# Moving the running sum of softplus tiles in the prompt stick-breaking attention from the Vector engine to GpSimd

A Trainium2 kernel in raw Bass, reviewed for correctness before it was run.

## The reference

~~~python
import math
import jax, jax.numpy as jnp
from jax import lax
import numpy as np
D_MODEL = 1024
BATCH = 1
SEQ = 2048
DEPTH = 1
DEC_BATCH = 8
DEC_SEQ = 4
PAST_LEN = 8192
PAGE_SIZE = 128
HEAD_DIM = 64
MIX_WIDTH = D_MODEL
N_HEADS_SB = (MIX_WIDTH // HEAD_DIM) // 2
N_HEADS_DIL = MIX_WIDTH // HEAD_DIM - N_HEADS_SB
W_SB = N_HEADS_SB * HEAD_DIM
W_DIL = N_HEADS_DIL * HEAD_DIM
DILATIONS = ((128, 1), (512, 4), (2048, 16))
W_MAX = max(w for w, _ in DILATIONS)
ROT_DIM = HEAD_DIM // 4
ROPE_THETA = 500000.0
Q_BLOCK = 128
PLE_DIM = 256
SB_BIAS_INIT = -8.0
EPS = 1e-6
kernel_name = "hymba_stickbreak_dilated_decoder_step"
def _rmsnorm(x, g):
    xf = x.astype(jnp.float32)
    out = xf * lax.rsqrt(jnp.mean(xf * xf, axis=-1, keepdims=True) + EPS)
    return (out * g.astype(jnp.float32)).astype(x.dtype)
def _rope(x, pos):
    half = ROT_DIM // 2
    inv = jnp.power(ROPE_THETA, -(jnp.arange(half, dtype=jnp.float32) * 2.0 / ROT_DIM))
    ang = pos.astype(jnp.float32)[:, None] * inv[None, :]
    cos = jnp.cos(ang)[:, None, :]
    sin = jnp.sin(ang)[:, None, :]
    xf = x.astype(jnp.float32)
    x1 = xf[..., :half]
    x2 = xf[..., half:ROT_DIM]
    out = jnp.concatenate([x1 * cos - x2 * sin, x2 * cos + x1 * sin, xf[..., ROT_DIM:]], axis=-1)
    return out.astype(x.dtype)
def _heads(t):
    return t.reshape(t.shape[:-1] + (-1, HEAD_DIM))
def _project(x, attn_norm, w_in):
    h = _rmsnorm(x, attn_norm)
    proj = jnp.einsum('bsd,de->bse', h, w_in)
    q_sb, k_sb, v_sb, z_sb, q_dl, k_dl, v_dl, z_dl = jnp.split(proj, 8, axis=-1)
    return (_heads(q_sb), _heads(k_sb), _heads(v_sb), z_sb,
            _heads(q_dl), _heads(k_dl), _heads(v_dl), z_dl)
def _stick_breaking(q, k, v, q_pos, k_pos, bias):
    z = jnp.einsum('bqhd,bkhd->bhqk', q, k).astype(jnp.float32) / math.sqrt(HEAD_DIM)
    z = z + bias.astype(jnp.float32)[None, :, None, None]
    mask = (k_pos[None, :] < q_pos[:, None])[None, None]
    log_1m = jnp.where(mask, jax.nn.log_sigmoid(-z), 0.0)
    rest = lax.cumsum(log_1m, axis=3, reverse=True) - log_1m
    a = jnp.where(mask, jnp.exp(jax.nn.log_sigmoid(z) + rest), 0.0)
    return jnp.einsum('bhqk,bkhd->bqhd', a.astype(v.dtype), v)
def _stick_breaking_prompt(q, k, v, bias):
    b, s, h, dh = q.shape
    nb = s // Q_BLOCK
    qb = q.reshape(b, nb, Q_BLOCK, h, dh).transpose(1, 0, 2, 3, 4)
    qpos = jnp.arange(s, dtype=jnp.int32).reshape(nb, Q_BLOCK)
    kpos = jnp.arange(s, dtype=jnp.int32)
    out = lax.map(lambda a: _stick_breaking(a[0], k, v, a[1], kpos, bias), (qb, qpos))
    return out.transpose(1, 0, 2, 3, 4).reshape(b, s, h, dh)
def _dilated_prompt(q, k, v, window, dil):
    b, s, h, dh = q.shape
    n_keys = window // dil
    blk = n_keys
    L = s // dil
    nb = -(-L // blk)
    pad = nb * blk - L
    def sub(t):
        t = t.reshape(b, L, dil, h, dh).transpose(0, 2, 1, 3, 4)
        t = jnp.pad(t, ((0, 0), (0, 0), (0, pad), (0, 0), (0, 0)))
        return t.reshape(b, dil, nb, blk, h, dh)
    def band(t):
        prev = jnp.pad(t, ((0, 0), (0, 0), (1, 0), (0, 0), (0, 0), (0, 0)))[:, :, :-1]
        return jnp.concatenate([prev, t], axis=3)
    qs = sub(q)
    kb = band(sub(k))
    vb = band(sub(v))
    sc = jnp.einsum('bgnqhd,bgnkhd->bgnhqk', qs, kb).astype(jnp.float32) / math.sqrt(HEAD_DIM)
    i = jnp.arange(blk)[:, None]
    j = jnp.arange(2 * blk)[None, :]
    dist = blk + i - j
    in_win = (dist >= 0) & (dist <= n_keys)
    mask = in_win[None] & ((jnp.arange(nb)[:, None, None] > 0) | (j[None] >= blk))
    sc = jnp.where(mask[None, None, :, None], sc, -jnp.inf)
    m = jnp.max(sc, axis=-1, keepdims=True)
    pw = jnp.exp(sc - m)
    l = jnp.sum(pw, axis=-1, keepdims=True)
    o = jnp.einsum('bgnhqk,bgnkhd->bgnqhd', (pw / l).astype(v.dtype), vb)
    lse = (m + jnp.log(l))[..., 0]
    o = o.reshape(b, dil, nb * blk, h, dh)[:, :, :L].transpose(0, 2, 1, 3, 4).reshape(b, s, h, dh)
    lse = lse.transpose(0, 1, 2, 4, 3).reshape(b, dil, nb * blk, h)[:, :, :L]
    lse = lse.transpose(0, 2, 1, 3).reshape(b, s, h)
    return o, lse
def _dilated_sample(q, k_all, v_all, window, dil, n_buf):
    n_keys = window // dil
    t = q.shape[1]
    idx = n_buf + jnp.arange(t)[:, None] - dil * jnp.arange(n_keys + 1)[None, :]
    valid = idx >= 0
    idx = jnp.maximum(idx, 0)
    kg = k_all[:, idx]
    vg = v_all[:, idx]
    sc = jnp.einsum('bqhd,bqjhd->bhqj', q, kg).astype(jnp.float32) / math.sqrt(HEAD_DIM)
    sc = jnp.where(valid[None, None], sc, -jnp.inf)
    m = jnp.max(sc, axis=-1, keepdims=True)
    pw = jnp.exp(sc - m)
    l = jnp.sum(pw, axis=-1, keepdims=True)
    o = jnp.einsum('bhqj,bqjhd->bqhd', (pw / l).astype(v_all.dtype), vg)
    lse = (m + jnp.log(l))[..., 0].transpose(0, 2, 1)
    return o, lse
def _combine(outs, lses):
    w = jax.nn.softmax(jnp.stack(lses, axis=0), axis=0)
    o = jnp.sum(w[..., None] * jnp.stack(outs, axis=0).astype(jnp.float32), axis=0)
    return o.astype(outs[0].dtype)
def _qk_norm_rope(q, k, pos, q_norm, k_norm):
    return _rope(_rmsnorm(q, q_norm), pos), _rope(_rmsnorm(k, k_norm), pos)
def _merge(x, o_sb, z_sb, o_dl, z_dl, p, out_norm_sb, out_norm_dil, w_out, w_ple, w_ple_gate):
    b, s = x.shape[0], x.shape[1]
    y_sb = _rmsnorm(o_sb.reshape(b, s, W_SB), out_norm_sb) * jax.nn.silu(z_sb)
    y_dl = _rmsnorm(o_dl.reshape(b, s, W_DIL), out_norm_dil) * jax.nn.silu(z_dl)
    x = x + jnp.einsum('bse,ed->bsd', jnp.concatenate([y_sb, y_dl], axis=-1), w_out)
    gate = jax.nn.sigmoid(jnp.einsum('bsd,de->bse', x, w_ple_gate))
    return x + gate * jnp.einsum('bsp,pd->bsd', p, w_ple)
def setup_inputs(seed: int = 0) -> dict:
    key = jax.random.key(seed)
    ks = jax.random.split(key, 24)
    f32 = jnp.float32
    n_pages = PAST_LEN // PAGE_SIZE
    n_used = DEC_BATCH * n_pages
    n_phys = n_used + max(1, n_used // 4)
    n_buf = min(W_MAX, PAST_LEN)
    nrm = lambda k, shp, sc=1.0: jax.random.normal(k, shp, f32) * sc
    page_table = jax.random.permutation(ks[0], n_phys)[:n_used].reshape(DEC_BATCH, n_pages).astype(jnp.int32)
    return {
        "x_prompt": nrm(ks[1], (BATCH, SEQ, D_MODEL)),
        "x_sample": nrm(ks[2], (DEC_BATCH, DEC_SEQ, D_MODEL)),
        "cache_k_sb": nrm(ks[3], (DEPTH, n_phys, PAGE_SIZE, N_HEADS_SB, HEAD_DIM)),
        "cache_v_sb": nrm(ks[4], (DEPTH, n_phys, PAGE_SIZE, N_HEADS_SB, HEAD_DIM)),
        "cache_k_win": nrm(ks[5], (DEPTH, DEC_BATCH, n_buf, N_HEADS_DIL, HEAD_DIM)),
        "cache_v_win": nrm(ks[6], (DEPTH, DEC_BATCH, n_buf, N_HEADS_DIL, HEAD_DIM)),
        "page_table": page_table,
        "p_prompt": nrm(ks[7], (DEPTH, BATCH, SEQ, PLE_DIM)),
        "p_sample": nrm(ks[8], (DEPTH, DEC_BATCH, DEC_SEQ, PLE_DIM)),
        "attn_norm": 1.0 + nrm(ks[9], (DEPTH, D_MODEL), 0.02),
        "w_in": nrm(ks[10], (DEPTH, D_MODEL, 4 * MIX_WIDTH), D_MODEL ** -0.5),
        "sb_bias": SB_BIAS_INIT + nrm(ks[18], (DEPTH, N_HEADS_SB), 0.1),
        "q_norm_dil": 1.0 + nrm(ks[11], (DEPTH, HEAD_DIM), 0.02),
        "k_norm_dil": 1.0 + nrm(ks[12], (DEPTH, HEAD_DIM), 0.02),
        "out_norm_sb": 1.0 + nrm(ks[13], (DEPTH, W_SB), 0.02),
        "out_norm_dil": 1.0 + nrm(ks[14], (DEPTH, W_DIL), 0.02),
        "w_out": nrm(ks[15], (DEPTH, MIX_WIDTH, D_MODEL), MIX_WIDTH ** -0.5),
        "w_ple": nrm(ks[16], (DEPTH, PLE_DIM, D_MODEL), PLE_DIM ** -0.5),
        "w_ple_gate": nrm(ks[17], (DEPTH, D_MODEL, D_MODEL), D_MODEL ** -0.5),
    }
def reference(x_prompt, x_sample, cache_k_sb, cache_v_sb, cache_k_win, cache_v_win, page_table,
              p_prompt, p_sample, attn_norm, w_in, sb_bias, q_norm_dil, k_norm_dil, out_norm_sb,
              out_norm_dil, w_out, w_ple, w_ple_gate):
    seq = x_prompt.shape[1]
    dec_b, dec_s = x_sample.shape[0], x_sample.shape[1]
    n_pages = page_table.shape[1]
    past = n_pages * cache_k_sb.shape[2]
    pos_p = jnp.arange(seq, dtype=jnp.int32)
    pos_s = past + jnp.arange(dec_s, dtype=jnp.int32)
    kpos_s = jnp.arange(past + dec_s, dtype=jnp.int32)
    wp = min(W_MAX, seq)
    xp, xs = x_prompt, x_sample
    ksb_p, vsb_p, ksb_s, vsb_s = [], [], [], []
    kw_p, vw_p, kw_s, vw_s = [], [], [], []
    for i in range(DEPTH):
        qa, ka, va, za, qb, kb, vb, zb = _project(xp, attn_norm[i], w_in[i])
        o_sb = _stick_breaking_prompt(qa, ka, va, sb_bias[i])
        qb, kb = _qk_norm_rope(qb, kb, pos_p, q_norm_dil[i], k_norm_dil[i])
        outs, lses = [], []
        for (win, dil) in DILATIONS:
            o, l = _dilated_prompt(qb, kb, vb, win, dil)
            outs.append(o)
            lses.append(l)
        o_dl = _combine(outs, lses)
        xp = _merge(xp, o_sb, za, o_dl, zb, p_prompt[i], out_norm_sb[i], out_norm_dil[i],
                    w_out[i], w_ple[i], w_ple_gate[i])
        ksb_p.append(ka)
        vsb_p.append(va)
        kw_p.append(kb[:, seq - wp:])
        vw_p.append(vb[:, seq - wp:])
        qa, ka, va, za, qb, kb, vb, zb = _project(xs, attn_norm[i], w_in[i])
        k_past = cache_k_sb[i][page_table].reshape(dec_b, past, N_HEADS_SB, HEAD_DIM)
        v_past = cache_v_sb[i][page_table].reshape(dec_b, past, N_HEADS_SB, HEAD_DIM)
        k_all = jnp.concatenate([k_past.astype(ka.dtype), ka], axis=1)
        v_all = jnp.concatenate([v_past.astype(va.dtype), va], axis=1)
        o_sb = _stick_breaking(qa, k_all, v_all, pos_s, kpos_s, sb_bias[i])
        qb, kb = _qk_norm_rope(qb, kb, pos_s, q_norm_dil[i], k_norm_dil[i])
        n_buf = cache_k_win.shape[2]
        kw_all = jnp.concatenate([cache_k_win[i].astype(kb.dtype), kb], axis=1)
        vw_all = jnp.concatenate([cache_v_win[i].astype(vb.dtype), vb], axis=1)
        outs, lses = [], []
        for (win, dil) in DILATIONS:
            o, l = _dilated_sample(qb, kw_all, vw_all, win, dil, n_buf)
            outs.append(o)
            lses.append(l)
        o_dl = _combine(outs, lses)
        xs = _merge(xs, o_sb, za, o_dl, zb, p_sample[i], out_norm_sb[i], out_norm_dil[i],
                    w_out[i], w_ple[i], w_ple_gate[i])
        ksb_s.append(ka)
        vsb_s.append(va)
        kw_s.append(kw_all[:, dec_s:])
        vw_s.append(vw_all[:, dec_s:])
    return (xp, xs,
            jnp.stack(ksb_p), jnp.stack(vsb_p), jnp.stack(ksb_s), jnp.stack(vsb_s),
            jnp.stack(kw_p), jnp.stack(vw_p), jnp.stack(kw_s), jnp.stack(vw_s))
_drawn_inputs = setup_inputs
def setup_inputs(seed=0):
    import zlib
    import numpy as np
    out = dict(_drawn_inputs(seed))
    spreads = {}
    factors = {'attn_norm': 2.82,
     'q_norm_dil': 8.0,
     'k_norm_dil': 3.121,
     'out_norm_sb': 8.0,
     'out_norm_dil': 8.0}
    for name, (base, spread) in spreads.items():
        noise = np.random.default_rng([zlib.crc32(name.encode()), seed]).standard_normal(out[name].shape)
        drawn = base * np.exp(spread * noise) if base else spread * noise
        out[name] = __import__('jax').numpy.asarray(drawn.astype(out[name].dtype))
    for name, factor in factors.items():
        out[name] = (out[name] * factor).astype(out[name].dtype)
    return out
~~~

## The kernel before

This version passed the check below.

Parts that the change does not touch are left out, as marked.

~~~python
import concourse.bass as bass
from concourse import mybir
from contextlib import ExitStack
F32 = mybir.dt.float32
F32R = mybir.dt.float32r
I32 = mybir.dt.int32
ALU = mybir.AluOpType
ACT = mybir.ActivationFunctionType
AX = mybir.AxisListType
P = 128
D = 1024
SEQ = 2048
DEC_B, DEC_S = 8, 4
NS = DEC_B * DEC_S
H, DH = 8, 64
W = H * DH
PAIRS = H // 2
PAGE, PAGES = 128, 64
WIN = 2048
PLE = 256
EPS = 1e-6
TILES = SEQ // P
KC = D // P
ROT = DH // 4
NEG = -3.0e38
BIG = 2.0 ** 60
LN_EXP_SET = 6
class Mem:
# ... lines 29 to 35 left out
    def sb(self, name, shape, dt=F32):
        return self.ctx.enter_context(self.nc.sbuf_tensor(f"{self.tag}_{name}", shape, dt))
    def ps(self, name, shape):
        return self.ctx.enter_context(self.nc.psum_tensor(f"{self.tag}_{name}", shape, F32))
    def sem(self, name):
        self.used.append(self.nc.alloc_semaphore(name=f"{self.tag}_{name}"))
# ... lines 42 to 57 left out
TICK = [None]
# ... lines 59 to 68 left out
def first(item):
    return isinstance(item, int) and item == 0
def last(item):
    return isinstance(item, int) and item == TILES
def project(nc, t, half):
    mixer_b = half == 1
    GROUPS = 4
    C0 = half * GROUPS * W
    QK_STEPS = 6
    ctx = ExitStack()
    with ctx:
# ... lines 80 to 137 left out
        HALF_WIN = (WIN - DEC_S) // 2
        block = ctx.enter_context(nc.Block())
        @block.sync
        def _(sp):
# ... lines 142 to 158 left out
            def body(item, slot, use):
# ... lines 160 to 165 left out
                for g in range(GROUPS):
                    if mixer_b and g < 2:
                        hold(sp, qk_step, QK_STEPS * item + QK_STEPS)
                    else:
# ... lines 170 to 173 left out
            for g in range(GROUPS):
                hold(sp, stored[g][0], 16 * (TILES // 2 + 1))
                hold(sp, stored[g][1], 16 * (TILES // 2))
        @block.gpsimd
        def _(pool):
            nc.gpsimd.memset(mhalf[:, :], -0.5).then_inc(mhalf_set, 1)
            hold(pool, mhalf_set, 1)
            def rms(item, slot, use):
                n = rows_of(item)
                hold(pool, x_squared, item + 1)
                if not (isinstance(item, int) and item < 2):
                    hold(pool, evacuated, GROUPS * item - GROUPS)
                nc.gpsimd.tensor_scalar(stat[0:n, slot, 1:2], stat[0:n, slot, 0:1], 1.0 / D, EPS,
                                        ALU.mult, ALU.add).then_inc(mean_done, 1)
                hold(pool, mean_done, item + 1)
                nc.gpsimd.tensor_tensor(stat[0:n, slot, 2:3], stat[0:n, slot, 1:2], mhalf[0:n, 0:1], ALU.pow) \
                    .then_inc(rms_done, 1)
                hold(pool, rms_done, 2 * item + 1)
                nc.gpsimd.tensor_scalar(stat[0:n, slot, 3:4], stat[0:n, slot, 2:3], 1.0 / 8, None, ALU.mult) \
                    .then_inc(rms_done, 1)
            def body(item, slot, use):
# ... lines 195 to 197 left out
                if not first(item):
                    b, j = (item - 1) // 2 if isinstance(item, int) else (use if slot else use - 1), 1 - slot
                    pool.dma_start(new_win[bass.ds(b, 1), j * HALF_WIN:(j + 1) * HALF_WIN, :],
                                   old_win[bass.ds(b, 1), DEC_S + j * HALF_WIN:DEC_S + (j + 1) * HALF_WIN, :]) \
                        .then_inc(win_copied, 16)
                if mixer_b:
                    hold(pool, ssum_done, item + 1)
                    nc.gpsimd.tensor_scalar(hstat[0:n, slot, 1, :], hstat[0:n, slot, 0, :], 1.0 / DH, EPS,
                                            ALU.mult, ALU.add).then_inc(hmean_done, 1)
                    hold(pool, hmean_done, item + 1)
                    nc.gpsimd.tensor_tensor(hstat[0:n, slot, 2, :], hstat[0:n, slot, 1, :], mhalf[0:n, :], ALU.pow) \
                        .then_inc(hrms_done, 1)
            rms(0, 0, 0)
            steps(pool, body)
            hold(pool, win_copied, 16 * 2 * DEC_B)
        @block.vector
        def _(dve):
# ... lines 215 to 232 left out
            def norm_rotate(item, slot, use):
                n = rows_of(item)
                dve.wait_ge(sq_done, item + 1)
                nc.vector.tensor_reduce(hstat[0:n, slot, 0, :], qk_sq[0:n, :].rearrange("p (h d) -> p h d", d=DH),
                                        AX.X, ALU.add).then_inc(ssum_done, 1)
                qk = out[0:n, slot, 0:2 * W].rearrange("p (h d) -> p h d", d=DH)
                dve.wait_ge(hrms_done, item + 1)
# ... lines 240 to 255 left out
                nc.vector.tensor_tensor(x1, rt[0:n, 0], rt[0:n, 1], ALU.subtract).then_inc(qk_step, 1)
                nc.vector.tensor_tensor(x2, rt[0:n, 2], rt[0:n, 3], ALU.add).then_inc(qk_step, 1)
            def body(item, slot, use):
                if not last(item):
# ... lines 260 to 265 left out
        def _(act):
# ... lines 267 to 282 left out
            def body(item, slot, use):
                n = rows_of(item)
                act.wait_ge(rms_done, 2 * item + 2)
                for g in range(GROUPS):
                    act.wait_ge(grp_done, GROUPS * item + g + 1)
                    if not (isinstance(item, int) and item < 2):
                        act.wait_ge(stored[g][slot], 16 * use)
                    r = 3 if (g == 0 and not mixer_b) else 2
                    nc.scalar.activation(out[0:n, slot, g * W:(g + 1) * W], ps_G[0:n, g, :], ACT.Copy,
                                         scale=stat[0:n, slot, r:r + 1]).then_inc(evacuated, 1)
# ... lines 293 to 304 left out
        def _(pe):
# ... lines 306 to 316 left out
            def body(item, slot, use):
                n = rows_of(item)
                pe.wait_ge(lo_done, 2 * item + 2)
                for g in range(GROUPS):
# ... lines 321 to 330 left out
                    mm.then_inc(grp_done, 1)
                    if g == 1 and not last(item):
                        turn(*following(item, slot, use))
            pe.wait_ge(consts, 80 if mixer_b else 32)
# ... lines 335 to 337 left out
def stick_breaking_prompt(nc, t):
    QT = 512 // P
    NQ = TILES // QT
    STEPS = []
    for Q in range(NQ):
        for s in range(QT * Q + QT):
            STEPS.append((Q, QT * Q + QT - 1 - s, s))
    NP = len(STEPS)
    NI = 2 * NP
    FILLS = 2 * NQ
    ZB = 6
    def first_col(i):
        Q, j, s = STEPS[i // 2]
        return max(0, j - QT * Q) * P
    def diagonal(i):
        return STEPS[i // 2][1] >= QT * STEPS[i // 2][0]
    DIAGS = sum(diagonal(i) for i in range(NI))
    def diags_to(i):
        return sum(diagonal(x) for x in range(i + 1))
    ctx = ExitStack()
    with ctx:
# ... lines 359 to 367 left out
        el = m.sb("el", [P, 4, 512])
        sp_ = m.sb("sp", [P, 4, 512])
        sp_hi = m.sb("sp_hi", [P, 4, 512], F32R)
        sp_lo = m.sb("sp_lo", [P, 4, 512], F32R)
        S = m.sb("S", [P, 2, 2, 512])
# ... lines 373 to 375 left out
        Z = m.ps("Z", [P, ZB, 512])
        O = m.ps("O", [P, 512])
        OB = m.ps("OB", [P, 512])
# ... lines 379 to 388 left out
        ln_done = m.sem("ln_done")
        sp_done = m.sem("sp_done")
        sp_masked = m.sem("sp_masked")
        hi_done = m.sem("hi_done")
        lo_done = m.sem("lo_done")
        S_done = m.sem("S_done")
        sum_done = m.sem("sum_done")
        a_done = m.sem("a_done")
        a_masked = m.sem("a_masked")
        av_done = m.sem("av_done")
        oT_copied = m.sem("oT_copied")
        o_turned = m.sem("o_turned")
        o_copied = m.sem("o_copied")
        o_stored = m.sem("o_stored")
        q_rows = t["q_sb"].rearrange("(n p) c -> p n c", p=P)
        k_rows = flat(t["k_sb_p"]).rearrange("(n p) c -> p n c", p=P)
        v_rows = flat(t["v_sb_p"]).rearrange("(n p) c -> p n c", p=P)
        o_rows = t["o_sb"].rearrange("(n p) c -> p n c", p=P)
        block = ctx.enter_context(nc.Block())
        @block.sync
        def _(sp):
            sp.dma_start(ident[:, :], t["ident"][:, :]).then_inc(consts, 16)
            sp.dma_start(suffix[:, :, :], t["suffix"].rearrange("a p c -> p a c")).then_inc(consts, 16)
            sp.dma_start(bias[:, :], t["sb_bias"][0:1, :].to_broadcast([P, H])).then_inc(consts, 16)
            for p in range(PAIRS):
                if p > 0:
                    sp.wait_ge(turned, FILLS * p)
                sp.dma_start(qk_in[:, 0, :, :], q_rows[:, :, p * P:(p + 1) * P]).then_inc(qk_loaded, 16)
                sp.dma_start(qk_in[:, 1, :, :], k_rows[:, :, p * P:(p + 1) * P]).then_inc(qk_loaded, 16)
                if p == 0:
                    sp.dma_start(v_all[:, :, :], v_rows).then_inc(v_loaded, 16)
                else:
                    sp.wait_ge(o_copied, NQ * p)
                    sp.dma_start(o_rows[:, :, (p - 1) * P:p * P], o_out[:, :, :]).then_inc(o_stored, 16)
            sp.wait_ge(o_copied, NQ * PAIRS)
            sp.dma_start(o_rows[:, :, (PAIRS - 1) * P:PAIRS * P], o_out[:, :, :]).then_inc(o_stored, 16)
            sp.wait_ge(o_stored, 16 * PAIRS)
        @block.gpsimd
        def _(pool):
            def high(p, i):
                c, B = first_col(i), NI * p
                pool.wait_ge(sp_done, B + i + 1)
                if diagonal(i):
                    blk = sp_[:, i % 4, c:c + P]
                    nc.gpsimd.affine_select(out=blk, in_=blk, compare_op=ALU.is_gt, fill=0.0, base=0,
                                            pattern=[[1, P]], channel_multiplier=-1).then_inc(sp_masked, 1)
                    pool.wait_ge(sp_masked, DIAGS * p + diags_to(i))
                if B + i >= 4:
                    pool.wait_ge(sum_done, B + i - 3)
                nc.gpsimd.tensor_copy(sp_hi[:, i % 4, c:512], sp_[:, i % 4, c:512]).then_inc(hi_done, 1)
            def cover(p, i):
                c = first_col(i)
                pool.wait_ge(a_done, NI * p + i + 1)
                blk = a[:, i % 4, c:c + P]
                nc.gpsimd.affine_select(out=blk, in_=blk, compare_op=ALU.is_gt, fill=0.0, base=0,
                                        pattern=[[1, P]], channel_multiplier=-1).then_inc(a_masked, 1)
            for p in range(PAIRS):
                for T in range(-2, NP):
                    for i in (2 * T, 2 * T + 1):
                        if T >= 0 and diagonal(i):
                            cover(p, i)
                    for i in (2 * T + 4, 2 * T + 5):
                        if i < NI:
                            high(p, i)
        @block.vector
        def _(dve):
            dve.wait_ge(consts, 48)
            nc.vector.tensor_copy(suf_r[:, :], suffix[:, 0, :]).then_inc(suf_done, 1)
            def cut(p, i):
                c = first_col(i)
                dve.wait_ge(exp_done, NI * p + i + 1)
                nc.vector.tensor_scalar(el[:, i % 4, c:512], el[:, i % 4, c:512], BIG, None, ALU.min).then_inc(cut_done, 1)
            def softplus(p, i):
                c, h = first_col(i), i % 2
                dve.wait_ge(ln_done, NI * p + i + 1)
                nc.vector.scalar_tensor_tensor(out=sp_[:, i % 4, c:512], in0=Z[:, i % ZB, c:512],
                                               scalar=bias[:, 2 * p + h:2 * p + h + 1], in1=el[:, i % 4, c:512],
                                               op0=ALU.add, op1=ALU.max).then_inc(sp_done, 1)
            def low(p, i):
                c, B = first_col(i), NI * p
                dve.wait_ge(hi_done, B + i + 1)
                if B + i >= 4:
                    dve.wait_ge(sum_done, B + i - 3)
                nc.vector.tensor_tensor(sp_lo[:, i % 4, c:512], sp_[:, i % 4, c:512],
                                        sp_hi[:, i % 4, c:512].bitcast(F32), ALU.subtract).then_inc(lo_done, 1)
            def add(p, i):
                c, h, B = first_col(i), i % 2, NI * p
                Q, j, s = STEPS[i // 2]
                if B + i >= 2:
                    dve.wait_ge(sum_done, B + i - 1)
                    dve.wait_ge(S_done, B + i - 1)
                c0 = 512 if s == 0 else first_col(i - 2)
                if c < c0:
                    op = nc.vector.tensor_copy(S[:, h, (s + 1) % 2, c:c0], sp_[:, i % 4, c:c0])
                if c0 < 512:
                    op = nc.vector.tensor_tensor(S[:, h, (s + 1) % 2, c0:512], S[:, h, s % 2, c0:512],
                                                 sp_[:, i % 4, c0:512], ALU.add)
                op.then_inc(S_done, 1)
            for p in range(PAIRS):
                for f in range(FILLS):
                    dve.wait_ge(turn_hi, FILLS * p + f + 1)
                    cols = slice((f % NQ) * 512, (f % NQ + 1) * 512)
                    nc.vector.tensor_tensor(T_lo[:, f // NQ, cols], Z[:, f % ZB, :],
                                            T_hi[:, f // NQ, cols].bitcast(F32), ALU.subtract).then_inc(turn_lo, 1)
                for T in range(-2, NP - 1):
                    for h in range(2):
                        i = 2 * T + 4 + h
                        if i < NI:
                            cut(p, i)
                        if T >= -1:
                            add(p, i - 2)
                    for i in (2 * T + 4, 2 * T + 5):
                        if i < NI:
                            softplus(p, i)
                    for i in (2 * T + 4, 2 * T + 5):
                        if i < NI:
                            low(p, i)
        @block.scalar
        def _(act):
            load_exp_ln_table(nc, act)
            act.wait_ge(consts, 48)
            def exp(p, i):
                c, h, B = first_col(i), i % 2, NI * p
                act.wait_ge(z_done, B + i + 1)
                if B + i >= 4:
                    act.wait_ge(sp_done, B + i - 3)
                nc.scalar.activation(el[:, i % 4, c:512], Z[:, i % ZB, c:512], ACT.Exp,
                                     bias=bias[:, 2 * p + h:2 * p + h + 1]).then_inc(exp_done, 1)
            def ln(p, i):
                c = first_col(i)
                act.wait_ge(cut_done, NI * p + i + 1)
                nc.scalar.activation(el[:, i % 4, c:512], el[:, i % 4, c:512], ACT.Ln, bias=1.0).then_inc(ln_done, 1)
            def weights(p, i):
                c, h = first_col(i), i % 2
                act.wait_ge(sum_done, NI * p + i + 1)
                if NP * p + i // 2 >= 2:
                    act.wait_ge(av_done, NP * p + i // 2 - 1)
                nc.scalar.activation(a[:, i % 4, c:512], Z[:, i % ZB, c:512], ACT.Exp,
                                     bias=bias[:, 2 * p + h:2 * p + h + 1]).then_inc(a_done, 1)
            def take_out(p, Q):
                act.wait_ge(av_done, NP * p + sum(1 for x in STEPS if x[0] <= Q))
                if NQ * p + Q > 0:
                    act.wait_ge(o_turned, NQ * p + Q)
                nc.scalar.activation(oT[:, :], O[:, :], ACT.Copy).then_inc(oT_copied, 1)
            def put_out(p, Q):
                act.wait_ge(o_turned, NQ * p + Q + 1)
                if Q == 0 and p > 0:
                    act.wait_ge(o_stored, 16 * p)
                nc.scalar.activation(o_out[:, QT * Q:QT * Q + QT, :], OB[:, :].rearrange("p (n d) -> p n d", d=P),
                                     ACT.Copy).then_inc(o_copied, 1)
            for p in range(PAIRS):
                for f in range(FILLS):
                    act.wait_ge(turned, FILLS * p + f + 1)
                    nc.scalar.activation(T_hi[:, f // NQ, (f % NQ) * 512:(f % NQ + 1) * 512], Z[:, f % ZB, :],
                                         ACT.Copy).then_inc(turn_hi, 1)
                for T in range(-2, NP + 3):
                    if 0 <= T - 2 < NP and STEPS[T - 2][1] == 0:
                        take_out(p, STEPS[T - 2][0])
                    for i in (2 * T, 2 * T + 1):
                        if 0 <= T < NP:
                            weights(p, i)
                    if 0 <= T - 3 < NP and STEPS[T - 3][1] == 0:
                        put_out(p, STEPS[T - 3][0])
                    for i in (2 * T + 4, 2 * T + 5):
                        if i < NI:
# ... lines 554 to 558 left out
        def _(pe):
# ... lines 560 to 562 left out
            def score(p, T):
                c, (Q, j, s) = first_col(2 * T), STEPS[T]
                if T >= ZB // 2:
                    pe.wait_ge(a_done, NI * p + 2 * (T - ZB // 2) + 2)
# ... lines 567 to 574 left out
            def sums(p, i):
                c, h, B = first_col(i), i % 2, NI * p
                s = STEPS[i // 2][2]
                pe.wait_ge(hi_done, B + i + 1)
                nc.tensor.matmul(Z[:, i % ZB, c:512], suf_r[:, :], sp_hi[:, i % 4, c:512], start=False, stop=False,
                                 skip_group_check=True)
                if s > 0:
                    pe.wait_ge(S_done, B + i - 1)
                    c0 = first_col(i - 2)
                    nc.tensor.matmul(Z[:, i % ZB, c0:512], suffix[:, 1, :], S[:, h, s % 2, c0:512], start=False,
                                     stop=False, skip_group_check=True)
                pe.wait_ge(lo_done, B + i + 1)
                nc.tensor.matmul(Z[:, i % ZB, c:512], suf_r[:, :], sp_lo[:, i % 4, c:512], start=False, stop=True,
                                 skip_group_check=True).then_inc(sum_done, 1)
            def weigh(p, T):
                c, (Q, j, s) = first_col(2 * T), STEPS[T]
                if diagonal(2 * T):
                    pe.wait_ge(a_masked, DIAGS * p + diags_to(2 * T + 1))
                else:
                    pe.wait_ge(a_done, NI * p + 2 * T + 2)
                if s == 0 and NQ * p + Q > 0:
                    pe.wait_ge(oT_copied, NQ * p + Q)
                for h in range(2):
# ... lines 598 to 608 left out
            for p in range(PAIRS):
# ... lines 610 to 617 left out
                pe.wait_ge(turn_lo, FILLS * p + FILLS)
                for T in range(-2, NP + 3):
                    if 0 <= T < NP:
                        sums(p, 2 * T)
                        sums(p, 2 * T + 1)
                    if T + 2 < NP:
                        score(p, T + 2)
                    if 0 <= T - 1 < NP:
                        weigh(p, T - 1)
                    if 0 <= T - 3 < NP and STEPS[T - 3][1] == 0:
                        turn_out(p, STEPS[T - 3][0])
def dilated_prompt(nc, t):
    DILS = (1, 4, 16)
    ITEMS = []
# ... lines 632 to 636 left out
    NI = len(ITEMS)
    FILLS, FB = 8, 4
# ... lines 639 to 654 left out
    with ctx:
# ... lines 656 to 670 left out
        Z = m.ps("Z", [P, 4, 512])
        ps_T = m.ps("ps_T", [P, 2, 512])
        O = m.ps("O", [P, 2, 512])
# ... lines 674 to 698 left out
        NB = 3
# ... lines 700 to 705 left out
        def slot_dmas(pp, u, br):
            seen = [DILS[b] for v in range(2) for b in range(NB)
                    if bslot(v, b) == bslot(u, br) and (v, b) <= (u, br)]
            return sum(DILS) * pp + sum(seen)
        block = ctx.enter_context(nc.Block())
        @block.sync
        def _(sp):
# ... lines 713 to 742 left out
            for p in range(PAIRS):
                for br in range(NB):
                    sp.wait_ge(av_done, NI * p + 1 + branch_items_to(br))
                    nxt = NB * p + br + 2
                    if nxt < NB * PAIRS:
                        load_v(nxt // NB, nxt % NB)
                    if br == 0 and 0 < p < PAIRS - 1:
                        load_qk(p + 1)
                    store(p, br)
        @block.vector
        def _(dve):
            dve.wait_ge(consts, 32)
            def body(pp, u, p):
                B, BF = NI * p, FILLS * p
# ... lines 757 to 761 left out
                for T in range(-2, NI + 3):
                    i = T + 2
                    if i < NI:
# ... lines 765 to 768 left out
                        if i >= 4:
                            dve.wait_ge(pt_done, B + i - 3)
                            dve.wait_ge(kept, B + i - 3)
                        nc.vector.tensor_tensor(sc[:, i % 4, :], Z[:, i % 4, :], masks[:, kind, :], ALU.add) \
                            .then_inc(masked, 1)
                        dve.wait_ge(masked, B + i + 1)
# ... lines 775 to 777 left out
                    if 0 <= i < NI:
# ... lines 779 to 784 left out
                        s = bslot(u, br)
                        if x == 0 and h == 0:
                            dve.wait_ge(br_free, NB * p + br + 1)
                        nc.vector.tensor_copy(keep[:, s, 0, x:x + nt, h], nmax[:, i % 4, 0:nt])
# ... lines 789 to 806 left out
        def _(act):
            load_exp_ln_table(nc, act)
            def body(pp, u, p):
                B, BF = NI * p, FILLS * p
# ... lines 811 to 814 left out
                for T in range(-1, NI + 2):
# ... lines 816 to 833 left out
                    i = T - 2
                    if 0 <= i < NI and closes(i):
                        br = ITEMS[i][0]
                        s = bslot(u, br)
# ... lines 838 to 841 left out
        def _(pe):
            pe.wait_ge(consts, 32)
            pe.sem_inc(av_done, 1)
            def body(pp, u, p):
                B, BF = NI * p, FILLS * p
# ... lines 847 to 855 left out
                for T in range(-3, NI + 2):
                    i = T + 3
                    if i < NI:
# ... lines 859 to 865 left out
                        for n, (x, pos, head) in enumerate(tiles(i)):
                            kpos = pos - dil * P if (w == 2 * P and not head) else pos
                            own = slice(pos, pos + dil * (P - 1) + 1, dil)
                            ks = slice(kpos, kpos + dil * (w - 1) + 1, dil)
# ... lines 870 to 884 left out
                    if 0 <= i < NI:
# ... lines 886 to 888 left out
                        if i >= 2:
                            pe.wait_ge(o_scaled, B + i - 1)
                        if x0 == 0 and h == 0:
                            pe.wait_ge(v_loaded[s], 16 * slot_dmas(pp, u, br))
                        first_mm = True
# ... lines 894 to 904 left out
def stick_breaking_sample(nc, t):
    C = H * DEC_S
    NC = 4
    GP = 4
    CK = GP * PAGE
    SPP = NC * GP
    NSB = PAGES // SPP
    N = DEC_B * NSB
    RING = 2 * NC
    TB = 4
    ctx = ExitStack()
    with ctx:
# ... lines 917 to 941 left out
        kT = m.sb("kT", [P, NC, PAIRS, CK])
        sp_ = m.sb("sp", [P, CK])
        S = m.sb("S", [P, CK])
        a = m.sb("a", [P, CK])
# ... lines 946 to 951 left out
        Z = m.ps("Z", [P, 512])
        AT = m.ps("AT", [P, 512])
        O = m.ps("O", [P, 512])
        R = m.ps("R", [P, 512])
# ... lines 956 to 974 left out
        ln_done = m.sem("ln_done")
        sp_done = m.sem("sp_done")
        S_done = m.sem("S_done")
        run_done = m.sem("run_done")
        off_done = m.sem("off_done")
# ... lines 980 to 989 left out
        NCONST = 10
# ... lines 991 to 1007 left out
        def _(sp):
# ... lines 1009 to 1030 left out
            sp.wait_ge(stored, 16 * DEC_B)
        @block.gpsimd
        def _(pool):
            pool.wait_ge(tables, 32)
            load_pages(pool, table_v, t["cache_v_sb"], v_ring, v_loaded,
                       lambda q: pool.wait_ge(av_done, (q - RING) // NC + 1), lambda b: None)
        @block.vector
        def _(dve):
# ... lines 1039 to 1054 left out
            dve.wait_ge(n_scored, 1)
            nc.vector.tensor_scalar(zn[:, :, :].rearrange(fl), ps_T[0:C, 2, 0:DEC_B * NS], bias[0:C, 0:1], None, ALU.add) \
                .then_inc(n_step, 1)
            dve.wait_ge(n_act, 1)
# ... lines 1059 to 1064 left out
            for b in range(DEC_B):
                sc = nc.vector.tensor_tensor_scan(Sn[:, b, :], ones[0:C, 0:NS], spn[:, b, ::-1], 0.0, ALU.mult, ALU.add)
            sc.then_inc(n_step, 1)
            dve.wait_ge(n_step, 5)
# ... lines 1069 to 1073 left out
            dve.wait_ge(n_turned, 1)
            nc.vector.tensor_scalar(base[:, :], AT[:, 0:DEC_B], -1.0, bias[:, 0:1], ALU.mult, ALU.add).then_inc(n_copied, 1)
            nc.vector.tensor_copy(aT_new[:, :, :].rearrange("p b c -> p (b c)"), ps_T[0:NS, 3, 0:DEC_B * C]).then_inc(n_copied, 1)
            dve.wait_ge(n_copied, 2)
# ... lines 1078 to 1084 left out
            def cut(n):
                dve.wait_ge(exp_done, n + 1)
                nc.vector.tensor_scalar(sp_[:, :], sp_[:, :], BIG, None, ALU.min).then_inc(cut_done, 1)
            def softplus(n):
                dve.wait_ge(ln_done, n + 1)
                nc.vector.scalar_tensor_tensor(out=sp_[:, :], in0=Z[:, :], scalar=bias[:, 0:1], in1=sp_[:, :],
                                               op0=ALU.add, op1=ALU.max).then_inc(sp_done, 1)
            def scan(n):
                s = n % NSB
                dve.wait_ge(sp_done, n + 1)
                if n > 0:
                    dve.wait_ge(arg_done, n)
                    dve.wait_ge(off_done, n)
                nc.vector.tensor_tensor_scan(S[:, :], ones[:, :], sp_[:, ::-1], 0.0, ALU.mult, ALU.add).then_inc(S_done, 1)
                if s < NSB - 1:
                    dve.wait_ge(S_done, n + 1)
                    if s == 0:
                        nc.vector.tensor_copy(run[:, 1:2], S[:, CK - 1:CK]).then_inc(run_done, 1)
                    else:
                        dve.wait_ge(run_done, (NSB - 1) * (n // NSB) + s)
                        nc.vector.tensor_tensor(run[:, s + 1:s + 2], run[:, s:s + 1], S[:, CK - 1:CK], ALU.add) \
                            .then_inc(run_done, 1)
            def argument(n):
                b = n // NSB
                dve.wait_ge(off_done, n + 1)
                nc.vector.tensor_tensor(shift[:, :], AT[:, 0:1], base[:, b:b + 1], ALU.add).then_inc(shift_done, 1)
                dve.wait_ge(shift_done, n + 1)
                nc.vector.scalar_tensor_tensor(out=a[:, :], in0=Z[:, :], scalar=shift[:, 0:1], in1=S[:, ::-1],
                                               op0=ALU.add, op1=ALU.subtract).then_inc(arg_done, 1)
            def mask(b):
                dve.wait_ge(av_done, NSB * b + NSB)
# ... lines 1116 to 1118 left out
            for n in range(-1, N):
# ... lines 1120 to 1122 left out
                if n >= 0:
                    cut(n)
                if n >= NSB and n % NSB == 0:
                    mask(n // NSB - 1)
                if nxt:
# ... lines 1128 to 1143 left out
        def _(act):
# ... lines 1145 to 1158 left out
            def exp(n):
                act.wait_ge(scored, n + 1)
                nc.scalar.activation(sp_[:, :], Z[:, :], ACT.Exp, bias=bias[:, 0:1]).then_inc(exp_done, 1)
            def ln(n):
                act.wait_ge(cut_done, n + 1)
                nc.scalar.activation(sp_[:, :], sp_[:, :], ACT.Ln, bias=1.0).then_inc(ln_done, 1)
            def weights(n):
                act.wait_ge(arg_done, n + 1)
# ... lines 1167 to 1177 left out
            for n in range(-1, N):
# ... lines 1179 to 1195 left out
                if nxt:
                    for x in (12, 14):
                        copy_page(n + 1, x)
                if n >= NSB and n % NSB == 0:
                    copy_rows(n // NSB - 1)
            copy_rows(DEC_B - 1)
        @block.tensor
        def _(pe):
# ... lines 1204 to 1230 left out
            def offset(n):
                s = n % NSB
                pe.wait_ge(S_done, n + 1)
                if n > 0:
                    pe.wait_ge(aT_copied, n)
# ... lines 1236 to 1245 left out
            def weigh(n):
# ... lines 1247 to 1255 left out
                for i in range(GP):
                    for j in range(NC):
                        mm = nc.tensor.matmul(O[j * C:(j + 1) * C, :], aT[:, i, j * C:(j + 1) * C], v_ring[:, (NC * n + j) % RING, i, :],
                                              start=(s == 0 and i == 0 and j > 0), stop=(s == NSB - 1 and i == GP - 1))
                mm.then_inc(av_done, 1)
            def score(n):
# ... lines 1262 to 1276 left out
            for n in range(-1, N):
# ... lines 1278 to 1288 left out
                if nxt:
                    for x in range(12, 16):
                        turn_page(n + 1, x)
                if n >= NSB and n % NSB == 0:
                    pick_rows(n // NSB - 1)
                if n >= 0:
# ... lines 1295 to 1298 left out
def dilated_sample(nc, t):
    C = H * DEC_S
    NA = 512 // P
    NT = NA + DEC_S
    KEYS = 2 * 512 + DEC_S
    ctx = ExitStack()
    with ctx:
# ... lines 1306 to 1326 left out
        O = m.ps("O", [P, 2, 512])
        R = m.ps("R", [P, 512])
# ... lines 1329 to 1361 left out
        def early(b, n):
            return isinstance(b, int) and b < n
        k_c, v_c = (t[n][0].rearrange("b s h d -> b s (h d)") for n in ("cache_k_win", "cache_v_win"))
        k_new, v_new_d = (t[n][0].rearrange("b s h d -> b s (h d)")[:, WIN - DEC_S:WIN, :] for n in ("k_win_s", "v_win_s"))
        block = ctx.enter_context(nc.Block())
        @block.sync
        def _(sp):
# ... lines 1369 to 1375 left out
            def load(b, slot, use):
                if not early(b, 2):
                    hold(sp, turned, NT * (b - 2) + NT)
                for buf, src, sem in ((k_in, k_c, k_loaded), (v_in, v_c, v_loaded)):
                    if buf is v_in and not early(b, 2):
                        hold(sp, av_done, b - 1)
                    sp.dma_start(buf[:, slot, 0:NA, :], rows(src, b)[WIN - 512:WIN, :].rearrange("(n p) c -> p n c", p=P)) \
# ... lines 1383 to 1393 left out
        def _(dve):
# ... lines 1395 to 1402 left out
            def scores(b, slot, use):
# ... lines 1404 to 1419 left out
                for x in range(2):
                    cols = slice(x * 512, (x + 1) * 512)
                    nc.vector.tensor_tensor(s[:, slot, cols], Sc[0:C, x, :], mask[:, cols], ALU.add)
                nc.vector.tensor_tensor(s[:, slot, 1024:KEYS], Sc[0:C, 2, 0:DEC_S], mask[:, 1024:KEYS], ALU.add).then_inc(masked, 1)
                dve.wait_ge(masked, b + 1)
                nc.vector.tensor_reduce(stat[:, slot, 0:1], s[:, slot, :], AX.X, ALU.max, negate=True).then_inc(max_done, 1)
                dve.wait_ge(exp_done, b + 1)
                nc.vector.tensor_tensor(s[:, slot, :], s[:, slot, :], count[:, :], ALU.mult).then_inc(counted, 1)
                dve.wait_ge(counted, b + 1)
                nc.vector.tensor_reduce(stat[:, slot, 1:2], s[:, slot, :], AX.X, ALU.add).then_inc(summed, 1)
                dve.wait_ge(summed, b + 1)
                nc.vector.reciprocal(stat[:, slot, 2:3], stat[:, slot, 1:2]).then_inc(inv_done, 1)
# ... lines 1432 to 1461 left out
        def _(pe):
# ... lines 1463 to 1469 left out
            def scores(b, slot, use):
# ... lines 1471 to 1473 left out
                for x in range(NT):
                    if not (early(b, 1) and x < 2):
                        pe.wait_ge(copied[x % 2], (NT // 2) * b + x // 2)
                    for pr in range(PAIRS):
# ... lines 1478 to 1512 left out
def merge(nc, t):
    PC = PLE // P
    ctx = ExitStack()
    with ctx:
# ... lines 1517 to 1537 left out
        T = m.ps("T", [P, 2, 512])
# ... lines 1539 to 1569 left out
        SH, FS = 10, 4
# ... lines 1571 to 1581 left out
        NW = len(sets)
# ... lines 1583 to 1645 left out
        @block.gpsimd
        def _(pool):
            nc.gpsimd.memset(mhalf[:, :], -0.5).then_inc(mhalf_set, 1)
            hold(pool, mhalf_set, 1)
            def rms(item):
# ... lines 1651 to 1656 left out
                hold(pool, mean_done, item + 1)
                nc.gpsimd.tensor_tensor(stat[0:n, 2, :], stat[0:n, 1, :], mhalf[0:n, :], ALU.pow).then_inc(rms_done, 1)
            def body(item, slot, use):
                if not last(item):
# ... lines 1661 to 1664 left out
        def _(dve):
# ... lines 1666 to 1677 left out
            def prepare(item):
# ... lines 1679 to 1689 left out
                dve.wait_ge(share_exp, item + 1)
                nc.vector.tensor_tensor(total[0:n], share[0:n, 0], share[0:n, 1], ALU.add).then_inc(share_step, 1)
                dve.wait_ge(share_step, s + 4)
                nc.vector.tensor_tensor(total[0:n], total[0:n], share[0:n, 2], ALU.add).then_inc(share_step, 1)
                dve.wait_ge(share_step, s + 5)
                nc.vector.reciprocal(total[0:n], total[0:n]).then_inc(share_step, 1)
# ... lines 1696 to 1703 left out
                dve.wait_ge(share_step, s + 8)
                nc.vector.tensor_tensor(o[0:n, 1, :], o[0:n, 1, :], o[0:n, 2, :], ALU.add).then_inc(share_step, 1)
                dve.wait_ge(share_step, s + 9)
                nc.vector.tensor_tensor(o[0:n, 1, :], o[0:n, 1, :], o[0:n, 3, :], ALU.add).then_inc(share_step, 1)
                dve.wait_ge(z_exp, 3 * item + 2)
                nc.vector.scalar_tensor_tensor(out=work[0:n, 0, :], in0=z[0:n, :], scalar=-1.0, in1=work[0:n, 0, :],
# ... lines 1710 to 1739 left out
            def final(item, slot, use):
# ... lines 1741 to 1751 left out
                dve.wait_ge(final_step, f + 3)
                nc.vector.tensor_tensor(out, out, x[0:n, slot, :], ALU.add).then_inc(final_step, 1)
            def body(item, slot, use):
                if not first(item):
# ... lines 1756 to 1923 left out
def build(nc, t):
    for name, shape in (("q_sb", [SEQ, W]), ("z_sb", [SEQ, W]), ("q_dl", [SEQ, W]), ("z_dl", [SEQ, W]),
# ... lines 1926 to 1928 left out
        t[name] = nc.dram_tensor(f"scratch_{name}", shape, F32).ap()
    with nc.semaphore("tick") as tick:
# ... lines 1931 to 1938 left out
INPUTS = ["x_prompt", "x_sample", "cache_k_sb", "cache_v_sb", "cache_k_win", "cache_v_win", "page_table",
          "p_prompt", "p_sample", "attn_norm", "w_in", "sb_bias", "q_norm_dil", "k_norm_dil", "out_norm_sb",
          "out_norm_dil", "w_out", "w_ple", "w_ple_gate"]
OUTPUTS = [("y_prompt", (1, SEQ, D)), ("y_sample", (DEC_B, DEC_S, D)),
# ... lines 1943 to 1946 left out
def shape_constants():
# ... lines 1948 to 1972 left out
    out["own_head4"] = np.tile(out["own_head"], (4, 1))
# ... lines 1974 to 1982 left out
def kernel(**inputs):
# ... lines 1984 to 1992 left out
    for name, a in arrays.items():
        t[name[3:]] = nc.dram_tensor(name, a.shape, mybir.dt.from_np(a.dtype), kind="ExternalInput").ap()
    for name, shape in OUTPUTS:
        t[name] = nc.dram_tensor(f"out_{name}", shape, F32, kind="ExternalOutput").ap()
# ... lines 1997 to 2000 left out
~~~

## The change

The prompt stick-breaking pass keeps, per head, a running sum `S` of the softplus tiles of the key blocks already visited, which TensorE then folds into the logits. The change moves that `add` from the Vector queue to the GpSimd queue, interleaved with the `high` copies, so that Vector is left with `cut`, `softplus` and `low`. On GpSimd, `add` waits for `sp_masked` or `sp_done` itself. The sums after a pair's last step, which nothing reads, are no longer computed.

~~~diff
--- before.py
+++ after.py
@@ -441,16 +441,32 @@
                 pool.wait_ge(a_done, NI * p + i + 1)
                 blk = a[:, i % 4, c:c + P]
                 nc.gpsimd.affine_select(out=blk, in_=blk, compare_op=ALU.is_gt, fill=0.0, base=0,
                                         pattern=[[1, P]], channel_multiplier=-1).then_inc(a_masked, 1)
+            def add(p, i):
+                c, h, B = first_col(i), i % 2, NI * p
+                Q, j, s = STEPS[i // 2]
+                pool.wait_ge(sp_masked if diagonal(i) else sp_done, DIAGS * p + diags_to(i) if diagonal(i) else B + i + 1)
+                if B + i >= 2:
+                    pool.wait_ge(sum_done, B + i - 1)
+                    pool.wait_ge(S_done, B + i - 1)
+                c0 = 512 if s == 0 else first_col(i - 2)
+                if c < c0:
+                    op = nc.gpsimd.tensor_copy(S[:, h, (s + 1) % 2, c:c0], sp_[:, i % 4, c:c0])
+                if c0 < 512:
+                    op = nc.gpsimd.tensor_tensor(S[:, h, (s + 1) % 2, c0:512], S[:, h, s % 2, c0:512],
+                                                 sp_[:, i % 4, c0:512], ALU.add)
+                op.then_inc(S_done, 1)
             for p in range(PAIRS):
                 for T in range(-2, NP):
                     for i in (2 * T, 2 * T + 1):
                         if T >= 0 and diagonal(i):
                             cover(p, i)
                     for i in (2 * T + 4, 2 * T + 5):
                         if i < NI:
                             high(p, i)
+                        if -1 <= T and i - 2 < NI - 2:
+                            add(p, i - 2)
         @block.vector
         def _(dve):
             dve.wait_ge(consts, 48)
             nc.vector.tensor_copy(suf_r[:, :], suffix[:, 0, :]).then_inc(suf_done, 1)
@@ -470,34 +486,18 @@
                 if B + i >= 4:
                     dve.wait_ge(sum_done, B + i - 3)
                 nc.vector.tensor_tensor(sp_lo[:, i % 4, c:512], sp_[:, i % 4, c:512],
                                         sp_hi[:, i % 4, c:512].bitcast(F32), ALU.subtract).then_inc(lo_done, 1)
-            def add(p, i):
-                c, h, B = first_col(i), i % 2, NI * p
-                Q, j, s = STEPS[i // 2]
-                if B + i >= 2:
-                    dve.wait_ge(sum_done, B + i - 1)
-                    dve.wait_ge(S_done, B + i - 1)
-                c0 = 512 if s == 0 else first_col(i - 2)
-                if c < c0:
-                    op = nc.vector.tensor_copy(S[:, h, (s + 1) % 2, c:c0], sp_[:, i % 4, c:c0])
-                if c0 < 512:
-                    op = nc.vector.tensor_tensor(S[:, h, (s + 1) % 2, c0:512], S[:, h, s % 2, c0:512],
-                                                 sp_[:, i % 4, c0:512], ALU.add)
-                op.then_inc(S_done, 1)
             for p in range(PAIRS):
                 for f in range(FILLS):
                     dve.wait_ge(turn_hi, FILLS * p + f + 1)
                     cols = slice((f % NQ) * 512, (f % NQ + 1) * 512)
                     nc.vector.tensor_tensor(T_lo[:, f // NQ, cols], Z[:, f % ZB, :],
                                             T_hi[:, f // NQ, cols].bitcast(F32), ALU.subtract).then_inc(turn_lo, 1)
-                for T in range(-2, NP - 1):
-                    for h in range(2):
-                        i = 2 * T + 4 + h
+                for T in range(-2, NP - 2):
+                    for i in (2 * T + 4, 2 * T + 5):
                         if i < NI:
                             cut(p, i)
-                        if T >= -1:
-                            add(p, i - 2)
                     for i in (2 * T + 4, 2 * T + 5):
                         if i < NI:
                             softplus(p, i)
                     for i in (2 * T + 4, 2 * T + 5):
~~~

## The check

The check is the build for the chip, then a run in the instruction-level simulator with its race detector on. The run must end, and the outputs must be finite and agree with the reference within bounds. The ways it can end:

A. it passes
B. a data race: two accesses to the same memory (SBUF, PSUM or DRAM) that nothing orders, a PSUM bank conflict among them
C. a semaphore race: a wait that different increments can meet, or an increment or clear that is not ordered with a wait and can change what the wait sees
D. deadlock or hang: instructions wait on each other for ever, whether the build finds the cycle, the simulator stops, or the run times out
E. NaN or inf turns up in an output or on the way
F. wrong values: finite, but they differ from the reference by more than the check allows
G. a read of memory that was never written or still holds another tile's data, or an access out of bounds
H. the build refuses the kernel: no space, an operand or instruction that the hardware rules do not allow, or a check of the builder such as low-precision accumulation
I. the chip stops the program with an error

## The review, before the run

Sizes: NQ = 4 and QT = 4, so NP = 4+8+12+16 = 40 and NI = 80 per pair. `sp_`, `el`, `sp_hi` and `sp_lo` have four slots (`i % 4`). `S` has two per head.

**Checked and safe**
- `add(i)` reading `sp_`: it waits for `sp_masked` on diagonal items and `sp_done` otherwise. `high(i)` was issued one trip earlier.
- `S` write after read: `add(i)` overwrites the half that `sums(i-2)` read. `pool.wait_ge(sum_done, B + i - 1)` covers that.
- `S` read after write: GpSimd waits `S_done >= B + i - 1`. `sums(i)` waits the same count on PE.
- The copy without its own increment precedes the incrementing `tensor_tensor` on one queue, as it did in the passing version.
- `op` is always bound: s = 0 gives a copy, s > 0 gives an addition.
- Vector's shorter `range(-2, NP - 2)` still reaches items 78 and 79 for `cut`, `softplus` and `low`.
- GpSimd touches only SBUF here, all float32. Shapes, dtypes and arithmetic are unchanged.
- Inside pair 0 there is no wait cycle. `add` needs `sums(i-2)`, which needs earlier highs, lows and adds.

**Reuse of `sp_` (least trusted place)**
`softplus(i+4)` overwrites the slot that `add(i)` reads. Previously both ran on Vector with `add(i)` earlier in the queue. `softplus` still waits only for `dve.wait_ge(ln_done, NI * p + i + 1)`.

GpSimd's order in one trip is `high(2T+2)`, `add(2T)`, `high(2T+3)`, `add(2T+1)`.
- Even items are covered. `low(2T+3)` waits for `hi_done` of `high(2T+3)`, which follows `add(2T)`. `softplus(2T+4)` follows that `low` on Vector.
- Odd items are not. `add(2T+1)` comes after the last `high` that Vector waits for.

The first case is `add(0, 1)` against `softplus(0, 5)`, both in slot 1. The add copies columns 384:512. Item 5 has j = 1, so its write covers 128:512, and the two overlap.

Every path into `softplus(5)` was followed:
- Vector: `low(3)` needs `hi_done` 4, which is before `add(1)`.
- ACT: `ln(5)` follows `cut(5)`, then `exp(5)`, which needs `z_done` and `sp_done >= 2`. `weights(0)` and `weights(1)` need only `sum_done`.
- PE: `z_done` comes from `score(2)`, after `sums(0)` and `sums(1)`. Both have s = 0 and skip the `S_done` wait.
- GpSimd's later signals: `a_masked` is first needed by `weigh(0)`, one PE trip later. `hi_done` 5 is needed by `low(4)`, which follows `softplus(5)` on Vector.

The first wait on `S_done >= 2` outside GpSimd is in `sums(3)`, also later. Nothing orders this read before this write. The ALU work in between probably keeps them apart in time, but a detector that follows ordering reports it early in pair 0. The same gap recurs on later odd items.

**Count of `S_done`**
`if -1 <= T and i - 2 < NI - 2` stops at add 77, so each pair makes 78 increments instead of 80. The waits still use `B = NI * p`. In pair 1, `add(1, 0)` waits for `S_done >= 79` while the count is 78. GpSimd then never issues `high(1, 3)`, `low(1, 3)` waits for ever, and `sums(1, 2)` wants 81. The two dropped values are indeed unread, but their increments are required. This is a certain hang if the run gets that far.

**Which comes first**
The unordered access happens at the third step of pair 0, and the hang only at the start of pair 1. A detector that sees only overlap in time could miss the first and leave the hang.

A fix needs two things: Vector waiting on `S_done >= B + i - 3` before `softplus(i)` when B + i >= 4, and 80 increments per pair.

Chances: A 1%, B 65%, C 1%, D 30%, E 0.5%, F 1%, G 0.5%, H 0.5%, I 0.5%.

Forecast: B

## The result

The version failed with a data race.

~~~text
RaceCondition: Single-core race (core 0)
WRITE(sbp_sp) without proper synchronization with prior op READ(sbp_sp) which is Pool instruction #185, but this WRITE is only synchronized with Pool instructions through #184.
Prior Instruction I-3237 :  PL TensorCopy wait:S[sbp_sp_masked]>=2 out=[dt.float32@sbp_S_set+1920:[[2048, 128], [1, 128]]] in=[dt.float32@sbp_sp_set+896:[[2048, 128], [1, 128]]]  update:S[sbp_S_done]++1
Current Instruction I-6077 : DVE TensorScalarPtr wait:S[sbp_ln_done]>=6 out=[dt.float32@sbp_sp_set+640:[[2048, 128], [1, 384]]] in=[dt.float32@sbp_Z_set+2688:[[3072, 128], [1, 384]], dt.float32@sbp_bias_set+1:[[8, 128], [1, 1]], dt.float32@sbp_el_set+640:[[2048, 128], [1, 384]]] op0=AluOpType.add reverse0=False op1=AluOpType.max reverse1=False apply_transpose=False is_tensor_scalar_addr=False is_scalar_tensor_tensor=True is_tensor_tensor_scan=False negate_second_output=False  update:S[sbp_sp_done]++1
~~~

## The repair

A later version passed the same check. Against the failing version:

~~~diff
--- before.py
+++ after.py
@@ -458,31 +458,33 @@
                 op.then_inc(S_done, 1)
             for p in range(PAIRS):
                 for T in range(-2, NP):
                     for i in (2 * T, 2 * T + 1):
                         if T >= 0 and diagonal(i):
                             cover(p, i)
                     for i in (2 * T + 4, 2 * T + 5):
                         if i < NI:
                             high(p, i)
-                        if -1 <= T and i - 2 < NI - 2:
+                        if -1 <= T and i - 2 < NI:
                             add(p, i - 2)
         @block.vector
         def _(dve):
             dve.wait_ge(consts, 48)
             nc.vector.tensor_copy(suf_r[:, :], suffix[:, 0, :]).then_inc(suf_done, 1)
             def cut(p, i):
                 c = first_col(i)
                 dve.wait_ge(exp_done, NI * p + i + 1)
                 nc.vector.tensor_scalar(el[:, i % 4, c:512], el[:, i % 4, c:512], BIG, None, ALU.min).then_inc(cut_done, 1)
             def softplus(p, i):
                 c, h = first_col(i), i % 2
                 dve.wait_ge(ln_done, NI * p + i + 1)
+                if NI * p + i >= 4:
+                    dve.wait_ge(S_done, NI * p + i - 3)
                 nc.vector.scalar_tensor_tensor(out=sp_[:, i % 4, c:512], in0=Z[:, i % ZB, c:512],
                                                scalar=bias[:, 2 * p + h:2 * p + h + 1], in1=el[:, i % 4, c:512],
                                                op0=ALU.add, op1=ALU.max).then_inc(sp_done, 1)
             def low(p, i):
                 c, B = first_col(i), NI * p
                 dve.wait_ge(hi_done, B + i + 1)
                 if B + i >= 4:
                     dve.wait_ge(sum_done, B + i - 3)
                 nc.vector.tensor_tensor(sp_lo[:, i % 4, c:512], sp_[:, i % 4, c:512],
~~~

## Which parts matter

Each of these was run through the same check:

- only the part of the repair at lines 467 to 467 (from `if -1 <= T and i - 2 < NI - 2:`) of the failing version: failed with a data race, as before
- only the part of the repair at lines 480 to 480 (from `nc.vector.scalar_tensor_tensor(out=sp_[:, i % 4, c:512], in0=Z[:, i % `) of the failing version: deadlocked ("DeadlockException: Deadlock detected! / simulate(): machine quiescent with 37 timeline(s) still parked — deadlock: /   core 0 I-12339: parked on DeviceAcquire { device: Engine { engine: PE, component: WAIT_STAGE }, role: OTHER, parts: DeviceParts { mask: 65535, mode: 0 } }")

## Why

**The fault.** The patch moves `add` from the Vector queue to the GpSimd queue. `add` reads `sp_[:, i % 4, ...]`, and `softplus(p, i + 4)` overwrites that slot on Vector. Before, both ran on Vector, and `add(p, i)` stood earlier in the code than `softplus(p, i + 4)`. Between the two stood `add(p, i + 2)`, and its wait for `S_done` was a wait for `add(p, i)`, which left the Vector queue with the move. After the move, `softplus` still waits only for `dve.wait_ge(ln_done, NI * p + i + 1)`.

**Decoding the message.** The prior read is a Pool copy waiting for `sbp_sp_masked` >= 2.
- Its output offset 1920 is 1·1024 + 1·512 + 384, so h = 1, half 1, column 384.
- Its input offset 896 is 512 + 384, so slot 1.
- With `diags_to(1)` = 2 in pair 0, this is the `tensor_copy` of `add(0, 1)`.

The write waits for `sbp_ln_done` >= 6, so it is item 5 of pair 0. Output offset 640 is 512 + 128, again slot 1, columns 128:512. Input offset 2688 in `Z` is 5·512 + 128. This is `softplus(0, 5)`, and it covers the columns that `add(0, 1)` reads.

**Why nothing orders them.** On GpSimd the trip T = -1 issues `high(2)`, `add(0)`, `high(3)`, `add(1)`. Vector's last wait on GpSimd before `softplus(5)` is in `low(3)`, for `hi_done` of `high(3)`. That copy directly precedes the copy of `add(1)`. The message says the same: the write is ordered through Pool instruction #184, and the read is #185. The path through ScalarE and TensorE adds nothing. `z_done` for item 5 follows `score(2)`, which comes after `sums(0)` and `sums(1)`, and both of these skip the `S_done` wait because s = 0.

**The repair of the race.** `softplus` gains a wait for `S_done` >= `NI * p + i - 3` once `NI * p + i` reaches 4. `add(i - 4)` brings the count to exactly that value, so the write starts after the read of its slot. This is a real ordering and not a silenced check.

**The second fault.** `i - 2 < NI - 2` stops at `add` 77, which gives 78 increments per pair, while every wait on `S_done` counts with `B = NI * p` and NI = 80. The repair's `i - 2 < NI` restores 80.

The runs of parts separate the two. The bound alone fails with a data race as before, so it does not touch the race. The wait alone deadlocks, which fits the short count. In that variant the Vector queue reaches `softplus(1, 2)`, which wants `S_done` >= 79 while pair 0 left 78. On GpSimd `high(1, 2)` stands before `add(1, 0)`. `high(1, 2)` waits for the `sp_done` of `softplus(1, 2)`, and only `add(1, 0)` or a later add could raise `S_done`. `add(1, 0)` itself also waits for 79, so it could not start either. Both parts of the repair are needed.

**Unrelated and unsettled.** The shortened Vector range `range(-2, NP - 2)` stays in the passing version, so it has no part in either failure. The deadlock text names a parked PE timeline without its semaphore, so the exact chain above comes from the code. How the failing version would behave past the race, with no detector, was not run.

## On a chip

The Trainium skill's "Trainium Architecture — The Big Picture" says that engines run in parallel and that unsynchronised access to the same memory is a real hazard, so a late `add` could fold item 5's softplus into `S` and give wrong sums. Whether the timing on a chip would ever let that happen is not shown. The short `S_done` count would hang on a chip too, by the code alone: in pair 1 GpSimd would wait for 79 with 78 counted, and only GpSimd raises that semaphore.

## The review in hindsight

The review was right. The deciding step was to ask what had ordered `add(i)` before `softplus(i+4)` until now, and then to split even items from odd ones by the position of `add` relative to the last `high` that Vector waits for. It named `add(0, 1)` against `softplus(0, 5)` in slot 1 with columns 384:512 inside 128:512, which is the pair in the message.

It also found the 78 increments against `NI * p`, ranked that behind the race because it cannot bite before pair 1, and named both changes that the repair makes. The run with only the wait added confirms that the race fix alone is not enough.

One flaw is a label: "GpSimd's order in one trip is `high(2T+2)`, `add(2T)`, `high(2T+3)`, `add(2T+1)`" describes the loop's trip T - 1, since trip T issues `high(2T+4)`. The items worked out from it are correct.

## What to carry to other kernels

When an instruction moves to another engine, list every buffer it reads or writes and every conflicting access to those buffers on its old engine: the waits that it made there leave the old engine with it, so check that some chain of waits orders each pair, and add a wait where none does. A wait on another engine's increment does not cover what that engine issued after it, so check whether the moved read stands before or after it. When dropping work whose result nobody reads, check whether its increments are still counted by waits in later trips.
